# Expert routing: shorter candidate lists for the product-key top-16, a new way to decode their positions, and four heads per trip

A Trainium2 kernel in Tile, reviewed for correctness before it was run.

## The reference

~~~python
import math
import jax, jax.numpy as jnp
from jax import lax
import numpy as np
D_MODEL = 2048
BATCH = 1
SEQ = 512
DEPTH = 1
CHUNK = 64
N_META = 16
Q_BLOCK = 128
EPS = 1e-6
NEG_BIG = -1e30
MLA_HEADS = 8
Q_LORA = 512
KV_LORA = 512
NOPE_DIM = 128
ROPE_DIM = 64
V_DIM = 128
ROPE_THETA = 10000.0
SB_HEADS = 8
SB_HEAD_DIM = 128
A_WIDTH = MLA_HEADS * V_DIM
B_WIDTH = SB_HEADS * SB_HEAD_DIM
IN_SPLITS = (Q_LORA, KV_LORA, ROPE_DIM, B_WIDTH, B_WIDTH, B_WIDTH, D_MODEL, D_MODEL)
IN_COLS = sum(IN_SPLITS)
PEER_HEADS = 8
PEER_NKEYS = 128
PEER_N_EXPERTS = PEER_NKEYS * PEER_NKEYS
PEER_TOPK = 16
PEER_QDIM = 256
PEER_HALF = PEER_QDIM // 2
PEER_BLOCK = 128
kernel_name = "hybrid_mla_stickbreaking_peer_block"
def _rmsnorm(x, g):
    xf = x.astype(jnp.float32)
    out = xf * lax.rsqrt(jnp.mean(xf * xf, axis=-1, keepdims=True) + EPS)
    return (out * g.astype(jnp.float32)).astype(x.dtype)
def _rope(x, cos, sin):
    xf = x.astype(jnp.float32)
    x1, x2 = xf[..., : ROPE_DIM // 2], xf[..., ROPE_DIM // 2:]
    return jnp.concatenate([x1 * cos - x2 * sin, x1 * sin + x2 * cos], axis=-1).astype(x.dtype)
def _to_blocks(a, nb):
    return jnp.moveaxis(a.reshape(a.shape[0], nb, Q_BLOCK, *a.shape[2:]), 1, 0)
def _from_blocks(a):
    a = jnp.moveaxis(a, 0, 1)
    return a.reshape(a.shape[0], a.shape[1] * a.shape[2], *a.shape[3:])
def _mla_attention(q_nope, q_rope, k_nope, k_rope, v, chunk_id):
    nb = q_nope.shape[1] // Q_BLOCK
    scale = 1.0 / math.sqrt(NOPE_DIM + ROPE_DIM)
    def block(args):
        qn, qr, cq = args
        s = (jnp.einsum('bqhd,bkhd->bhqk', qn, k_nope)
             + jnp.einsum('bqhr,bkr->bhqk', qr, k_rope)).astype(jnp.float32) * scale
        visible = cq[:, None] >= chunk_id[None, :]
        s = jnp.where(visible, s, NEG_BIG)
        p = jax.nn.softmax(s, axis=-1).astype(v.dtype)
        return jnp.einsum('bhqk,bkhd->bqhd', p, v)
    out = lax.map(block, (_to_blocks(q_nope, nb), _to_blocks(q_rope, nb),
                          chunk_id.reshape(nb, Q_BLOCK)))
    return _from_blocks(out)
def _stick_breaking_attention(q, k, v, pos):
    nb = q.shape[1] // Q_BLOCK
    scale = 1.0 / math.sqrt(SB_HEAD_DIM)
    def block(args):
        qb, pq = args
        z = jnp.einsum('bqhd,bkhd->bhqk', qb, k).astype(jnp.float32) * scale
        strict = pq[:, None] > pos[None, :]
        log_beta = jax.nn.log_sigmoid(z)
        log_1m = jnp.where(strict, jax.nn.log_sigmoid(-z), 0.0)
        cs = jnp.cumsum(log_1m, axis=-1)
        rest = cs[..., -1:] - cs
        a = jnp.where(strict, jnp.exp(log_beta + rest), 0.0).astype(v.dtype)
        return jnp.einsum('bhqk,bkhd->bqhd', a, v)
    out = lax.map(block, (_to_blocks(q, nb), pos.reshape(nb, Q_BLOCK)))
    return _from_blocks(out)
def _peer(xn, w_q, sub_keys, u, v):
    b, lp, d = xn.shape
    n_tok = b * lp
    xt = xn.reshape(n_tok // PEER_BLOCK, PEER_BLOCK, d)
    def block(xb):
        q = (xb @ w_q).reshape(PEER_BLOCK, PEER_HEADS, 2, PEER_HALF)
        s = jnp.einsum('thcd,hcnd->thcn', q, sub_keys).astype(jnp.float32)
        s1, i1 = lax.top_k(s[:, :, 0], PEER_TOPK)
        s2, i2 = lax.top_k(s[:, :, 1], PEER_TOPK)
        cand_s = (s1[..., :, None] + s2[..., None, :]).reshape(PEER_BLOCK, PEER_HEADS, -1)
        cand_i = (i1[..., :, None] * PEER_NKEYS + i2[..., None, :]).reshape(PEER_BLOCK, PEER_HEADS, -1)
        top_s, top_pos = lax.top_k(cand_s, PEER_TOPK)
        idx = jnp.take_along_axis(cand_i, top_pos, axis=-1)
        g = jax.nn.softmax(top_s, axis=-1).reshape(PEER_BLOCK, -1)
        idx = idx.reshape(PEER_BLOCK, -1)
        h = jnp.einsum('tkd,td->tk', u[idx], xb)
        act = (g * jax.nn.gelu(h.astype(jnp.float32), approximate=False)).astype(xb.dtype)
        return jnp.einsum('tk,tkd->td', act, v[idx])
    return lax.map(block, xt).reshape(b, lp, d)
def setup_inputs(seed: int = 0) -> dict:
    key = jax.random.key(seed)
    ks = jax.random.split(key, 20)
    f32 = jnp.float32
    def nrm(k, shape, scale):
        return jax.random.normal(k, shape, f32) * scale
    def gain(k, shape):
        return 1.0 + 0.05 * jax.random.normal(k, shape, f32)
    offsets = jax.random.randint(ks[1], (BATCH, 1), 0, 64) * CHUNK
    positions = (offsets + jnp.arange(SEQ, dtype=jnp.int32)[None, :]).astype(jnp.int32)
    return {
        "x": nrm(ks[0], (BATCH, SEQ, D_MODEL), 1.0),
        "positions": positions,
        "meta_tokens": nrm(ks[2], (N_META, D_MODEL), 1.0),
        "norm_mix_g": gain(ks[3], (DEPTH, D_MODEL)),
        "w_in": nrm(ks[4], (DEPTH, D_MODEL, IN_COLS), D_MODEL ** -0.5),
        "mla_q_norm_g": gain(ks[5], (DEPTH, Q_LORA)),
        "mla_w_uq": nrm(ks[6], (DEPTH, Q_LORA, MLA_HEADS * (NOPE_DIM + ROPE_DIM)), Q_LORA ** -0.5),
        "mla_kv_norm_g": gain(ks[7], (DEPTH, KV_LORA)),
        "mla_w_uk": nrm(ks[8], (DEPTH, KV_LORA, MLA_HEADS * NOPE_DIM), KV_LORA ** -0.5),
        "mla_w_uv": nrm(ks[9], (DEPTH, KV_LORA, MLA_HEADS * V_DIM), KV_LORA ** -0.5),
        "w_branch_a": nrm(ks[10], (DEPTH, A_WIDTH, D_MODEL), A_WIDTH ** -0.5),
        "w_branch_b": nrm(ks[11], (DEPTH, B_WIDTH, D_MODEL), B_WIDTH ** -0.5),
        "w_out": nrm(ks[12], (DEPTH, D_MODEL, D_MODEL), D_MODEL ** -0.5),
        "norm_ffn_g": gain(ks[13], (DEPTH, D_MODEL)),
        "peer_w_q": nrm(ks[14], (DEPTH, D_MODEL, PEER_HEADS * PEER_QDIM), D_MODEL ** -0.5),
        "peer_sub_keys": nrm(ks[15], (DEPTH, PEER_HEADS, 2, PEER_NKEYS, PEER_HALF), PEER_HALF ** -0.5),
        "peer_u": nrm(ks[16], (DEPTH, PEER_N_EXPERTS, D_MODEL), D_MODEL ** -0.5),
        "peer_v": nrm(ks[17], (DEPTH, PEER_N_EXPERTS, D_MODEL), 0.2),
        "final_norm_g": gain(ks[18], (D_MODEL,)),
    }
def reference(x, positions, meta_tokens, norm_mix_g, w_in, mla_q_norm_g, mla_w_uq,
              mla_kv_norm_g, mla_w_uk, mla_w_uv, w_branch_a, w_branch_b, w_out,
              norm_ffn_g, peer_w_q, peer_sub_keys, peer_u, peer_v, final_norm_g):
    b, seq, d = x.shape
    length = seq + N_META
    lp = ((length + Q_BLOCK - 1) // Q_BLOCK) * Q_BLOCK
    n_pad = lp - length
    meta = jnp.broadcast_to(meta_tokens.astype(x.dtype)[None], (b, N_META, d))
    h = jnp.concatenate([meta, x, jnp.zeros((b, n_pad, d), x.dtype)], axis=1)
    idx = jnp.arange(lp, dtype=jnp.int32)
    chunk_id = jnp.where(idx < N_META, 0, 1 + (idx - N_META) // CHUNK)
    rot_pos = jnp.concatenate([
        jnp.broadcast_to(jnp.arange(N_META, dtype=jnp.int32)[None], (b, N_META)),
        N_META + positions,
        jnp.zeros((b, n_pad), jnp.int32)], axis=1)
    inv_freq = ROPE_THETA ** (-jnp.arange(ROPE_DIM // 2, dtype=jnp.float32) / (ROPE_DIM // 2))
    ang = rot_pos.astype(jnp.float32)[..., None] * inv_freq
    cos, sin = jnp.cos(ang), jnp.sin(ang)
    split_at = list(np.cumsum(IN_SPLITS)[:-1])
    for l in range(DEPTH):
        hn = _rmsnorm(h, norm_mix_g[l])
        proj = hn @ w_in[l]
        c_q, c_kv, k_rope, q_sb, k_sb, v_sb, gate_a, gate_b = jnp.split(proj, split_at, axis=-1)
        q = (_rmsnorm(c_q, mla_q_norm_g[l]) @ mla_w_uq[l]).reshape(b, lp, MLA_HEADS, NOPE_DIM + ROPE_DIM)
        q_nope = q[..., :NOPE_DIM]
        q_rope = _rope(q[..., NOPE_DIM:], cos[:, :, None], sin[:, :, None])
        ckv = _rmsnorm(c_kv, mla_kv_norm_g[l])
        k_nope = (ckv @ mla_w_uk[l]).reshape(b, lp, MLA_HEADS, NOPE_DIM)
        v_a = (ckv @ mla_w_uv[l]).reshape(b, lp, MLA_HEADS, V_DIM)
        k_rope = _rope(k_rope, cos, sin)
        y_a = _mla_attention(q_nope, q_rope, k_nope, k_rope, v_a, chunk_id).reshape(b, lp, A_WIDTH)
        y_b = _stick_breaking_attention(
            q_sb.reshape(b, lp, SB_HEADS, SB_HEAD_DIM),
            k_sb.reshape(b, lp, SB_HEADS, SB_HEAD_DIM),
            v_sb.reshape(b, lp, SB_HEADS, SB_HEAD_DIM), idx).reshape(b, lp, B_WIDTH)
        merged = (jax.nn.sigmoid(gate_a) * (y_a @ w_branch_a[l])
                  + jax.nn.sigmoid(gate_b) * (y_b @ w_branch_b[l]))
        h = h + merged @ w_out[l]
        h = h + _peer(_rmsnorm(h, norm_ffn_g[l]), peer_w_q[l], peer_sub_keys[l], peer_u[l], peer_v[l])
    h = _rmsnorm(h, final_norm_g)
    return h[:, N_META:N_META + seq]
_drawn_inputs = setup_inputs
def setup_inputs(seed=0):
    import zlib
    import numpy as np
    out = dict(_drawn_inputs(seed))
    spreads = {}
    factors = {'mla_q_norm_g': 8.0, 'mla_kv_norm_g': 7.213, 'norm_ffn_g': 8.0}
    for name, (base, spread) in spreads.items():
        noise = np.random.default_rng([zlib.crc32(name.encode()), seed]).standard_normal(out[name].shape)
        drawn = base * np.exp(spread * noise) if base else spread * noise
        out[name] = __import__('jax').numpy.asarray(drawn.astype(out[name].dtype))
    for name, factor in factors.items():
        out[name] = (out[name] * factor).astype(out[name].dtype)
    return out
~~~

## The kernel before

This version passed the check below.

Parts that the change does not touch are left out, as marked.

~~~python
import math
from contextlib import ExitStack
import numpy as np
import concourse.bass as bass
import concourse.tile as tile
from concourse import mybir
F32 = mybir.dt.float32
F32R = mybir.dt.float32r
BF16 = mybir.dt.bfloat16
I32 = mybir.dt.int32
U32 = mybir.dt.uint32
AF = mybir.ActivationFunctionType
ALU = mybir.AluOpType
AX = mybir.AxisListType
PSUM = bass.MemoryType.PSUM
DRAM = bass.MemoryType.DRAM
NOSYNC = mybir.DependencyInfo(mybir.DependencyClass.NoSync, mybir.DependencyReason.DATA)
SYNC = mybir.DependencyInfo(mybir.DependencyClass.Sync, mybir.DependencyReason.DATA)
P = 128
D = 2048
KC = D // P
SEQ = 512
META = 16
LEN = SEQ + META
EPS = 1e-6
NEG = -1e30
H = 8
QL = 512
ROPE = 64
NK = 128
NE = NK * NK
TOPK = 16
TA = SEQ - P
NB = 42
RB = P // NB
PB, KB = NB * RB, -(-P // RB)
ND = TA - NB
NT = 3
GRP = 4
TB = 32
NBT = -(-ND // TB)
QM, QS = 3, 5
NG = NK // GRP
STAY = (6, 7)
STEPS = [[(g, q) for q in ((0, 1, 2) if i % 2 == 0 else (3, 4, 5)) for g in (i - 1, i) if 0 <= g < NG] +
         [(i, q) for q in STAY if i < NG] for i in range(NG + 1)]
BLOCKS = [b for step in STEPS for b in step]
assert len(set(BLOCKS)) == len(BLOCKS) == 8 * NG
IN_SPLITS = (512, 512, 64, 1024, 1024, 1024, D, D)
OFFS = np.cumsum((0,) + IN_SPLITS)
CONST = {}
MIXER_CONST = ("tri", "perm", "neg", "qlo", "negrow", "freq", "sign", "halfpi")
def _constants():
    p = np.arange(P)
    cols = {
        "ident": np.eye(P),
        "ones": np.ones((P, P)),
        "tri": (p[:, None] >= p[None, :]),
        "perm": (p[:, None] == (p[None, :] ^ 32)),
        "neg": np.where(p[None, :] <= p[:, None], NEG, 0.0),
        "qlo": np.where(p[None, :] < 64, 1.0, 0.0) * np.ones((P, 1)),
        "negrow": np.full((P, 64), NEG),
        "freq": (10000.0 ** (-((p % 32) / 32.0)))[:, None],
        "sign": np.where(p % 64 < 32, -1.0, 1.0)[:, None],
        "iota": np.arange(TOPK)[None, :] * np.ones((P, 1)),
        "sel": (p[:, None] // RB == np.arange(NB)[None, :]),
        "eps": np.full((P, 1), EPS),
# ... lines 68 to 70 left out
    for part in range(2):
        arrs, o = [], 0
        for k, v in cols.items():
            if (k in MIXER_CONST) == bool(part):
# ... lines 75 to 77 left out
                arrs.append(v)
        out.append(np.ascontiguousarray(np.concatenate(arrs, axis=1)))
    return out
CONST_ARR = _constants()
GAINS = {"mix": (0, 16), "q": (16, 20), "kv": (20, 24), "ffn": (24, 40), "fin": (40, 56)}
FRONT = []
# ... lines 84 to 104 left out
FIDX = {n: i for i, n in enumerate(FRONT)}
def _layout(x, positions, meta_tokens, norm_mix_g, w_in, mla_q_norm_g, mla_w_uq, mla_kv_norm_g,
# ... lines 107 to 117 left out
    def tile_of(name, m, hf):
# ... lines 119 to 123 left out
        if name == "kr":
            w = w_in[:, OFFS[2]:OFFS[3]]
            return half(np.concatenate([w, w], axis=1), hf)
        if name in ("uq", "uqr", "uk"):
            if name == "uk":
# ... lines 129 to 131 left out
            else:
                w = [np.concatenate([w_uq[:, hh * 192 + P:(hh + 1) * 192]
                                     for hh in (4 * m + 2 * j, 4 * m + 2 * j + 1)], axis=1)
                     for j in range(2)]
            return np.concatenate([blk(a) for a in w], axis=1)
        if name == "uv":
            w = w_uv[:, m * 512:(m + 1) * 512].reshape(2, 2, P, 512)[hf]
# ... lines 139 to 151 left out
    front = np.empty((len(FRONT), P, 1024), np.float32)
    for i, n in enumerate(FRONT):
        front[i] = tile_of(*n)
    ut = u.reshape(NK, NK, 2, 8, P).transpose(0, 2, 4, 3, 1).reshape(NK * 2, P, 1024)
    vb = v.reshape(NG, GRP, P, 8, 256).transpose(0, 3, 2, 1, 4).reshape(NG, 8, P, 1024)
    vb = np.stack([vb[b] for b in BLOCKS])
    xt = np.concatenate([f(meta_tokens), f(x)[0]], axis=0).T.reshape(KC, P, LEN)
    pos = np.concatenate([np.arange(META, dtype=np.int32), f(positions)[0].astype(np.int32)])
    gains = np.concatenate([f(g).reshape(-1, P).T for g in
                            (norm_mix_g, mla_q_norm_g, mla_kv_norm_g, norm_ffn_g, final_norm_g)], axis=1)
    c = np.ascontiguousarray
    return {"front": front, "ut": c(ut), "vb": c(vb), "u": c(u), "v": c(v), "xt": c(xt),
            "pos": c(pos[None]), "gains": c(gains), "const": CONST_ARR[0], "const_m": CONST_ARR[1],
            "iota": c(np.broadcast_to(np.arange(P, dtype=np.float32), (P, P)))}
def _two_pi_pieces(scale):
    out, rest = [], 2.0 * math.pi * scale
# ... lines 168 to 173 left out
def body(tc, nc, a, dbg=None):
    V, S, T, G, SP = nc.vector, nc.scalar, nc.tensor, nc.gpsimd, nc.sync
    top = ExitStack()
    cp = top.enter_context(tc.tile_pool(name="const", bufs=1, side="left"))
    wp = top.enter_context(tc.tile_pool(name="weights", bufs=3, side="left"))
    pp = top.enter_context(tc.tile_pool(name="psum", bufs=8, space=PSUM))
    dp = top.enter_context(tc.tile_pool(name="dram", bufs=1, space=DRAM))
    def ps_tile(name="ps"):
        return pp.tile([P, 512], F32, name=name, tag="ps")
    more = {"n": 0, "pool": None, "of": (4, (1,))}
    def raw_half():
        return wp.tile([P, 1024], F32, name="wr", tag="wr", bufs=4)
    def wtile(src, eng=None, parts=False):
        more["n"] += 1
        extra = more["pool"] is not None and more["n"] % more["of"][0] in more["of"][1]
        w_ = more["pool"] if extra else wp
        raw = raw_half()
        hi = w_.tile([P, 1024], F32R, name="wh", tag="wh")
        lo = w_.tile([P, 1024], F32R, name="wl", tag="wl")
# ... lines 193 to 212 left out
    def ln_exp(after=None):
        ins = S.preload_act_table_set("natural_log_exp_and_others")
        if after is not None:
            tc.add_manual_dep(ins.ins, after.ins.name, NOSYNC, reason="after the last function of another set")
    ln_exp()
    gn = cp.tile([P, 56], F32, name="gn")
    SP.dma_start(gn, a["gains"])
    csts = [cp.tile([P, CONST_ARR[0].shape[1]], F32, name="cst")]
    def C(k):
        return csts[CONST[k][0]][:, CONST[k][1]:CONST[k][2]]
    def gain(k):
        return gn[:, GAINS[k][0]:GAINS[k][1]]
    ident, ones = C("ident"), C("ones")
    gates = dp.tile([2, KC, P, SEQ], F32, name="gates")
    ht_d = dp.tile([KC, P, SEQ], F32, name="ht_d")
    gwb_d = dp.tile([NB, RB * KB], F32, name="gwb_d")
    eob_d = dp.tile([NB, RB * KB], I32, name="eob_d")
    h_d = dp.tile([NG, P, GRP, ND], F32, name="h_d")
    g_d = dp.tile([NG, P, NBT, GRP, TB], F32, name="g_d")
    def rstd(out, ssq, n, dim, pool, tags=("rs_v", "rs_r", "rs_t"), bufs=None):
        w = n // (2 if n > 512 else 1)
        for c0 in range(0, n, w):
            ps = ps_tile()
            T.matmul(ps[:, :w], ones, ssq[:, c0:c0 + w], start=True, stop=True)
            v = pool.tile([P, 512], F32, name="rs_v", tag=tags[0], bufs=bufs)
            r0 = pool.tile([P, 512], F32, name="rs_r", tag=tags[1], bufs=bufs)
            t = pool.tile([P, 512], F32, name="rs_t", tag=tags[2], bufs=bufs)
            v, r0, t = v[:, :w], r0[:, :w], t[:, :w]
            S.activation(t, ps[:, :w], AF.Ln, scale=1.0 / dim, bias=C("eps"))
            V.tensor_scalar(v, ps[:, :w], 1.0 / dim, EPS, ALU.mult, ALU.add)
            S.activation(r0, t, AF.Exp, scale=-0.5)
            V.tensor_mul(t, r0, r0)
            V.tensor_mul(t, t, v)
            V.tensor_scalar(t, t, -0.5, 1.5, ALU.mult, ALU.add)
            V.tensor_mul(out[:, c0:c0 + w], r0, t)
    mixer = ExitStack()
    mp = mixer.enter_context(tc.tile_pool(name="mixer", bufs=1, side="left"))
    csts.append(mp.tile([P, CONST_ARR[1].shape[1]], F32, name="cst_m"))
    tri_r = mp.tile([P, P], F32R, name="tri_r")
    ones_r = mp.tile([P, P], F32R, name="ones_r")
    bf = mp.tile([P, 3 * P + 64], BF16, name="bf")
    ident_b, neg_b, qlo_b, negrow_b = bf[:, :P], bf[:, P:2 * P], bf[:1, 2 * P:3 * P], bf[:1, 3 * P:]
    cos_t = mp.tile([P, LEN], F32, name="cos_t")
    sin_t = mp.tile([P, LEN], F32, name="sin_t")
    cqs = mp.tile([P, 4, SEQ], F32, name="cqs")
    ckvs = mp.tile([P, 4, LEN], F32, name="ckvs")
    krs = mp.tile([P, LEN], F32, name="krs")
    yb = mp.tile([P, H, SEQ], F32, name="yb")
    stage = ExitStack()
    xp = stage.enter_context(tc.tile_pool(name="x", bufs=1, side="right"))
    xh = xp.tile([P, KC, LEN], F32R, name="xh")
    xl = xp.tile([P, KC, LEN], F32R, name="xl")
    rx = xp.tile([P, LEN], F32, name="rx")
    ssx = xp.tile([P, LEN], F32, name="ssx")
    QC = [(META, SEQ)]
    KCOLS = [(0, 264), (264, 264)]
    def proj(name, m, cols):
# ... lines 270 to 278 left out
        return pss
    first = [ps_tile(), ps_tile()]
    with tc.tile_pool(name="load", bufs=3, side="right") as lp:
        def load_x(c):
            raw = lp.tile([P, LEN], F32, name="raw", bufs=KC)
            SP.dma_start(raw, a["xt"][c])
            more["xh"] = S.activation(xh[:, c], raw, AF.Copy, scale=gain("mix")[:, c:c + 1])
            more["xl"] = V.scalar_tensor_tensor(xl[:, c], raw, gain("mix")[:, c:c + 1], xh[:, c].bitcast(F32),
                                   ALU.mult, ALU.subtract)
            raws.append(raw)
        raws = []
        for hf in range(2):
# ... lines 291 to 299 left out
            for k in range(8):
                s, kk = slice(k * P, (k + 1) * P), 8 * hf + k
                for ps, (wh, wl, _) in zip(first, ws):
                    mm3(ps, wh[:, s], wl[:, s], xh[:, kk, META:], xl[:, kk, META:], kk == 0, kk == KC - 1)
        third = proj("cq", 2, QC)
        for c, raw in enumerate(raws):
            sq = S.activation(ssx if c == 0 else raw, raw, AF.Square)
            tc.add_manual_dep(sq.ins, more["xh"].ins.name, NOSYNC, reason="after the parts")
            if c:
                add = V.tensor_add(ssx, ssx, raw)
                tc.add_manual_dep(add.ins, more["xl"].ins.name, NOSYNC, reason="after the parts")
    SP.dma_start(csts[0], a["const"])
    SP.dma_start(csts[1], a["const_m"])
    V.tensor_copy(tri_r, C("tri"))
    V.tensor_copy(ones_r, ones)
    V.tensor_copy(bf[:, :P], ident)
    V.tensor_copy(bf[:, P:2 * P], C("neg"))
    V.tensor_copy(bf[:, 2 * P:3 * P], C("qlo"))
    V.tensor_copy(bf[:, 3 * P:], C("negrow"))
    ap_ = stage.enter_context(tc.tile_pool(name="sba", bufs=1, side="right"))
# ... lines 320 to 324 left out
    def lora_sum(raw, n, tag):
        ssq = ap_.tile([P, LEN], F32, name="lssq", tag=tag, bufs=1)[:, :n]
        for m in range(4):
            if m == 0:
                G.tensor_mul(ssq, raw[:, m], raw[:, m])
            else:
                sq = ap_.tile([P, LEN], F32, name="lsq", tag="ex", bufs=1)[:, :n]
# ... lines 332 to 334 left out
    def lora_norm(raw, ssq, n, gk):
        r = ap_.tile([P, LEN], F32, name="lr", tag="ex", bufs=1)[:, :n]
        rstd(r, ssq, n, QL, ap_, ("spl", "vh", "vl"))
        for m in range(4):
            V.scalar_tensor_tensor(raw[:, m], raw[:, m], gain(gk)[:, m:m + 1], r, ALU.mult, ALU.mult)
    pss = [first[:1], first[1:], third, proj("cq", 3, QC)]
    rstd(rx, ssx, LEN, D, ap_, ("spl", "vh", "vl"))
# ... lines 342 to 348 left out
    SO = (0, 512, 912, 1184, 1328, 1344)
    SN = (512, 400, 272, 144, 16)
    SJ = (0, 112, 240, 368, 496)
    SG = ((0, (0,)), (512, (1,)), (912, (2, 3, 4)))
    kh = ap_.tile([P, 640], F32R, name="kh")
    kl = ap_.tile([P, 640], F32R, name="kl")
    vr = ap_.tile([P, 640], F32, name="vr")
# ... lines 356 to 360 left out
    def sb_q(h):
        qh = ap_.tile([P, SEQ], F32R, name="qh", bufs=2)
        ql = ap_.tile([P, SEQ], F32R, name="ql", bufs=2)
# ... lines 364 to 367 left out
    def sb_k(h):
        kraw = ap_.tile([P, 1344], F32, name="kraw", tag="ex")[:, :LEN]
# ... lines 370 to 373 left out
    def sb_vt(h):
        vh = ap_.tile([P, 5, P], F32R, name="vh")
        vl = ap_.tile([P, 5, P], F32R, name="vl")
# ... lines 377 to 383 left out
    def sb_z(h):
        qh, ql = qhl.pop(h)
        zs = ap_.tile([P, 1344], F32, name="zs")
        ex = ap_.tile([P, 1344], F32, name="ex")
        sph = ap_.tile([P, 1344], F32R, name="sph")
        spl = ap_.tile([P, 1344], F32R, name="spl")
# ... lines 390 to 409 left out
        rsh = ap_.tile([P, 832], F32R, name="rsh")
        rsl = ap_.tile([P, 832], F32R, name="rsl")
# ... lines 412 to 414 left out
    def sb_c(h):
# ... lines 416 to 432 left out
        ah = ap_.tile([P, 1344], F32R, name="ah", tag="sph")
        al = ap_.tile([P, 1344], F32R, name="al", tag="spl")
# ... lines 435 to 449 left out
    def gate(n):
        for _ in range(n):
            m, gi = gate_todo.pop(0)
            gt = ap_.tile([P, SEQ], F32, name="gt", bufs=2)
            ev = evac(gt, proj(("ga", "gb")[gi], m, QC), QC)
            S.dma_start(gates[gi, m], gt)
    def rotary():
        pi_ = ap_.tile([P, LEN], I32, name="pi_", tag="zs", bufs=1)
        ang = ap_.tile([P, LEN], F32, name="ang", tag="ex", bufs=1)
        k1 = ap_.tile([P, LEN], F32, name="k1", tag="sph", bufs=1)
        k0 = ap_.tile([P, LEN], F32, name="k0", tag="spl", bufs=1)
# ... lines 461 to 511 left out
    yp = yap.enter_context(tc.tile_pool(name="ya", bufs=1, side="right", reuse_waits="tile"))
    ya = yp.tile([P, H, SEQ], F32, name="ya")
    stage = ExitStack()
    lp = stage.enter_context(tc.tile_pool(name="mla", bufs=1, side="right", reuse_waits="tile"))
    cqh = lp.tile([P, 4, SEQ], F32R, name="cqh")
    cql = lp.tile([P, 4, SEQ], F32R, name="cql")
    ckh = lp.tile([P, 4, LEN], F32R, name="ckh")
    ckl = lp.tile([P, 4, LEN], F32R, name="ckl")
    krh = lp.tile([P, LEN], F32R, name="krh")
    krl = lp.tile([P, LEN], F32R, name="krl")
# ... lines 522 to 524 left out
    def rope(dh, dl, raw, cols):
        for c0, n in cols:
# ... lines 527 to 529 left out
            t1 = lp.tile([P, SEQ], F32, name="t1", bufs=1)[:, :n]
            t2 = lp.tile([P, SEQ], F32, name="t2", bufs=1)[:, :n]
# ... lines 532 to 535 left out
    def values(hf):
        vnh = lp.tile([P, 5, 512], F32R, name="vnh")
        vnl = lp.tile([P, 5, 512], F32R, name="vnl")
# ... lines 539 to 560 left out
    PO = (0, 144, 416, 816, 1344)
    def mla_r(hf):
        w = front("uqr", hf)
        for j in range(2):
            (ps,) = lora(w, j, cqh, cql, [(0, SEQ)])
            raw = lp.tile([P, SEQ], F32, name="qrr", bufs=2)
            S.activation(raw, ps, AF.Copy)
            qr[2 * hf + j] = raw
    def mla_rope(hp):
        rh = lp.tile([P, SEQ], F32R, name="rh", bufs=2)
        rl = lp.tile([P, SEQ], F32R, name="rl", bufs=2)
        rope(rh, rl, qr[hp], QC)
        qr[hp] = (rh, rl)
    def mla_p(h):
# ... lines 575 to 577 left out
        qnh = lp.tile([P, SEQ], F32R, name="qnh", bufs=2)
        qnl = lp.tile([P, SEQ], F32R, name="qnl", bufs=2)
        knh = lp.tile([P, LEN], F32R, name="knh", bufs=2)
        knl = lp.tile([P, LEN], F32R, name="knl", bufs=2)
        (ps,) = lora(qk["w"][0], hj, cqh, cql, [(0, SEQ)])
        split(qnh, qnl, ps)
        yield
        for ps, (c0, n) in zip(lora(qk["w"][1], hj, ckh, ckl, KCOLS), KCOLS):
            split(knh[:, c0:c0 + n], knl[:, c0:c0 + n], ps[:, :n])
        qk[h] = (qnh, qnl, knh, knl)
        yield
    def mla_s(h):
        qnh, qnl, knh, knl = qk.pop(h)
        rh, rl = qr[h // 2]
        rs = slice(h % 2 * ROPE, (h % 2 + 1) * ROPE)
        pt = lp.tile([P, PO[4]], F32, name="pt", bufs=2)
        for i in range(4):
# ... lines 595 to 597 left out
            mx = lp.tile([P, 2], F32, name="mx", bufs=2)
            sm = lp.tile([P, 2], F32, name="sm", bufs=2)
            nb = lp.tile([P, 1], F32, name="nb", bufs=2)
            pss = []
            for pi, (c0, n) in enumerate(parts):
                ps = ps_tile()
                ks = slice(c0, c0 + n)
# ... lines 605 to 607 left out
                mm3(ps[:, :n], rh[rs, qs], rl[rs, qs], krh[rs, ks], krl[rs, ks], False, True)
                V.reduce_max(mx[:, pi:pi + 1], ps[:, :n], axis=AX.X)
                pss.append(ps)
            if len(parts) > 1:
                V.tensor_tensor(mx[:, :1], mx[:, :1], mx[:, 1:], ALU.max)
            V.tensor_scalar(nb, mx[:, :1], -at_scale, None, ALU.mult)
            o = PO[i]
            for pi, (c0, n) in enumerate(parts):
                S.activation(pt[:, o + c0:o + c0 + n], pss[pi][:, :n], AF.Exp, bias=nb, scale=at_scale,
                             accum_out=sm[:, pi:pi + 1])
            if len(parts) > 1:
                V.tensor_add(sm[:, :1], sm[:, :1], sm[:, 1:])
            V.reciprocal(sm[:, :1], sm[:, :1])
            V.tensor_scalar(pt[:, o:o + nk], pt[:, o:o + nk], sm[:, :1], None, ALU.mult)
            if i == 3:
                pts[h] = pt
            yield
    def mla_y(h):
        pt = pts.pop(h)
# ... lines 627 to 629 left out
        for b in (0, 4, 1, 2, 3, None):
            new = None
            if b is not None:
# ... lines 633 to 637 left out
                th = lp.tile([P, SEQ], F32R, name="th", bufs=2)
                tl_ = lp.tile([P, SEQ], F32R, name="tl_", bufs=2)
                split(th[:r, :n], tl_[:r, :n], ps[:r, :n])
                new = (b, i0, r, n, th, tl_)
            yield
            if pend is not None:
                b, i0, r, n, th, tl_ = pend
# ... lines 645 to 676 left out
    sp2 = stage.enter_context(tc.tile_pool(name="branch", bufs=1, side="right"))
    ys = []
    for n, y in (("a", ya), ("b", yb)):
        yh_ = sp2.tile([P, H, SEQ], F32R, name=f"yh_{n}")
        yl_ = sp2.tile([P, H, SEQ], F32R, name=f"yl_{n}")
# ... lines 682 to 686 left out
    bp = merge.enter_context(tc.tile_pool(name="merge", bufs=1, side="left"))
    mgh = bp.tile([P, KC, SEQ], F32R, name="mgh")
    mgl = bp.tile([P, KC, SEQ], F32R, name="mgl")
    for m in range(KC):
        acc = []
        for name, yh_, yl_, gi in (("wa", *ys[0], 0), ("wb", *ys[1], 1)):
            gt = sp2.tile([P, SEQ], F32, name="g2", bufs=4)
# ... lines 694 to 707 left out
    xp_ = top.enter_context(tc.tile_pool(name="natural", bufs=1, side="right"))
    xg = xp_.tile([P, D], F32, name="xg")
    xgb = xp_.tile([P, D], F32, name="xgb")
    hgp = hgs.enter_context(tc.tile_pool(name="hg", bufs=1, side="right"))
    hgh = hgp.tile([P, KC, SEQ], F32R, name="hgh")
    hgl = hgp.tile([P, KC, SEQ], F32R, name="hgl")
    rh_ = hgp.tile([P, SEQ], F32, name="rh_")
    gr_last = hgp.tile([P, 2, P], F32, name="gr_last")
    rcol = hgp.tile([P, 1], F32, name="rcol")
    rcolb = hgp.tile([P, 1], F32, name="rcolb")
    with tc.tile_pool(name="outp", bufs=2, side="right") as op:
        late = []
        def natural(m, gr):
            pt_ = ps_tile()
            for j, (x_, w) in enumerate(((xg, P), (xgb, PB))):
                T.transpose(pt_[:w, j * P:(j + 1) * P], gr[:, j, :w], ident)
                S.activation(x_[:w, m * P:(m + 1) * P], pt_[:w, j * P:(j + 1) * P], AF.Copy)
        for m in range(KC):
            xr = op.tile([P, SEQ], F32, name="xr", bufs=3)
# ... lines 727 to 737 left out
            if m == KC - 1:
                sq = op.tile([P, SEQ], F32, name="hsq")
                S.activation(sq, xr, AF.Square)
                V.tensor_add(rh_, rh_, sq)
            S.activation(hgh[:, m], xr, AF.Copy, scale=gm)
            V.scalar_tensor_tensor(hgl[:, m], xr, gm, hgh[:, m].bitcast(F32), ALU.mult, ALU.subtract)
            if m < KC - 1:
                sq = rh_ if m == 0 else op.tile([P, SEQ], F32, name="hsq")
# ... lines 746 to 748 left out
            gr = op.tile([P, 2, P], F32, name="gr") if m < KC - 1 else gr_last
            V.tensor_scalar(gr[:, 0], xr[:, TA:], gm, None, ALU.mult)
            V.tensor_scalar(gr[:, 1, :PB].rearrange("p (t r) -> p t r", r=RB),
                            xr[:, ND:TA, None].to_broadcast([P, NB, RB]), gm, None, ALU.mult)
            late.append((m, gr))
            if m:
# ... lines 755 to 760 left out
    rp = rt.enter_context(tc.tile_pool(name="routes", bufs=1, side="left"))
    act = rp.tile([P, P], F32, name="act")
    gw_all = rp.tile([P, 4, P], F32, name="gw_all")
    eo = rp.tile([P, P], I32, name="eo")
    actb = rp.tile([P, KB], F32, name="actb")
    gwb = rp.tile([P, KB], F32, name="gwb")
    eob = rp.tile([P, KB], I32, name="eob")
    stage = ExitStack()
    rk = stage.enter_context(tc.tile_pool(name="rank", bufs=1, side="right"))
    v1 = rk.tile([P, 4, 16, TOPK], F32, name="v1")
    i1 = rk.tile([P, 4, 16, TOPK], U32, name="i1")
    def top16(vals, idx, src, n):
        wk = rk.tile([P, n], F32, name="wk", tag=f"wk{n}")
# ... lines 774 to 777 left out
        V.max_index(idx[:, 8:], vals[:, 8:], wk)
    iota = C("iota")
    sh2 = [P, H, TOPK]
    er = rk.tile([P, P], I32, name="er")
    keys = {}
    def spread_rows():
        b0 = ND - (NT - 1) * P
        nil = rk.tile([NB, RB * KB - P], F32, name="nil")
# ... lines 786 to 793 left out
    def route(ti, n, pool):
        shp = [P, n, TOPK, TOPK]
        tv = pool.tile([P, H, TOPK], F32, name="tv", bufs=1)
        ef = keys[ti] = pool.tile([P, 2, H, TOPK], F32, name="ef", bufs=1)
        for h0 in range(0, H, n):
            hs = slice(2 * h0, 2 * (h0 + n))
            vv, ii = (t[:, ti, hs].rearrange("p (h c) k -> p h c k", c=2) for t in (v1, i1))
            i1f = pool.tile([P, n, 2, TOPK], F32, name="i1f", bufs=1)
            V.tensor_copy(i1f, ii)
            cand = pool.tile([P, n, TOPK, TOPK], F32, name="cand", bufs=1)
            V.tensor_tensor(cand, vv[:, :, 0, :, None].to_broadcast(shp), vv[:, :, 1, None, :].to_broadcast(shp), ALU.add)
            yield
            tp = pool.tile([P, n, TOPK], U32, name="tp", bufs=1)
            for h in range(n):
                top16(tv[:, h0 + h], tp[:, h], cand[:, h].rearrange("p a b -> p (a b)"), 256)
                yield
            for c, (op_, arg) in enumerate(((ALU.logical_shift_right, 4), (ALU.bitwise_and, 15))):
                pu = pool.tile([P, n, TOPK], U32, name="pu", bufs=1)
                pf = pool.tile([P, n, TOPK], F32, name="pf", bufs=1)
                V.tensor_scalar(pu, tp, arg, None, op_)
                V.tensor_copy(pf, pu)
                oh = pool.tile([P, n, TOPK, TOPK], F32, name="oh", tag="cand", bufs=1)
                V.tensor_tensor(oh, pf[:, :, :, None].to_broadcast(shp), iota[:, None, None, :].to_broadcast(shp), ALU.is_equal)
                yield
                V.tensor_tensor(oh, oh, i1f[:, :, c, None, :].to_broadcast(shp), ALU.mult)
                yield
                V.reduce_sum(ef[:, c, h0:h0 + n], oh, axis=AX.X)
                yield
        e_ = pool.tile([P, H, TOPK], F32, name="e_", bufs=1)
        V.scalar_tensor_tensor(e_, ef[:, 0], float(NK), ef[:, 1], ALU.mult, ALU.add)
        ev = e_.rearrange("p h k -> p (h k)")
        if ti == 3:
            V.tensor_copy(eo, ev)
        gw = gw_all[:, ti].rearrange("p (h k) -> p h k", k=TOPK)
        V.tensor_tensor(gw, tv, tv[:, :, :1].to_broadcast(sh2), ALU.subtract)
        S.activation(gw, gw, AF.Exp)
        sm = pool.tile([P, H], F32, name="gsum", bufs=1)
        V.reduce_sum(sm, gw, axis=AX.X)
        V.reciprocal(sm, sm)
        V.tensor_tensor(gw, gw, sm[:, :, None].to_broadcast(sh2), ALU.mult)
        if ti == NT - 1:
            V.tensor_copy(er, ev)
    early = route(3, 2, rk)
    with tc.tile_pool(name="score", bufs=2, side="left") as sp_, \
            tc.tile_pool(name="normed", bufs=8, side="right") as xn:
        raws = []
        def raw_in():
            t = xn.tile([P, ND], F32, name="xn")
# ... lines 842 to 844 left out
        def scores(hc, qh, ql):
            ps = ps_tile()
            skh, skl = sk["now"]
            s = slice(hc % 8 * P, (hc % 8 + 1) * P)
            for ti in range(4):
                t = slice(ti * P, (ti + 1) * P)
                mm3(ps[:, t], qh[:, t], ql[:, t], skh[:, s], skl[:, s], True, True)
            sc = sp_.tile([P, 4, NK], F32, name="sc")
            S.activation(sc, ps.rearrange("p (t n) -> p t n", n=NK), AF.Copy)
            for ti in (3, 2, 0, 1):
                top16(v1[:, ti, hc], i1[:, ti, hc], sc[:, ti], NK)
            if hc % 4 == 3:
                for _ in range(9):
                    next(early, None)
        late = []
        wq = {(0, hf): front("wq", 0, hf, G if hf else V) for hf in range(2)}
        for _ in range(8):
            raw_in()
        for hc in range(16):
# ... lines 864 to 872 left out
            qh = sp_.tile([P, SEQ], F32R, name="pqh")
            ql = sp_.tile([P, SEQ], F32R, name="pql")
            qf = sp_.tile([P, SEQ], F32, name="qf")
            if hc == 0:
                for hf in range(2):
                    wq[1, hf] = front("wq", 1, hf)
                for m in range(KC):
                    V.scalar_tensor_tensor(raws[m], raws[m], gain("ffn")[:, m:m + 1], rh_[:, :ND], ALU.mult, ALU.mult)
                    split(hgh[:, m, :ND], hgl[:, m, :ND], raws[m])
                    if len(raws) < KC:
# ... lines 883 to 889 left out
            if hc == 1:
                pt_ = ps_tile()
                rr = sp_.tile([P, 4, NK], F32, name="sc")[:, 0]
                V.tensor_copy(rr[:, :PB].rearrange("p (t r) -> p t r", r=RB), rh_[:, ND:TA, None].to_broadcast([P, NB, RB]))
                T.transpose(pt_[:, :P], rh_[:, TA:], ident)
                T.transpose(pt_[:PB, P:2 * P], rr[:, :PB], ident)
# ... lines 896 to 899 left out
            if hc % 8 == 0:
                wr_ = raw_half()
                skh = sp_.tile([P, 1024], F32R, name="skh", bufs=1)
                skl = sp_.tile([P, 1024], F32R, name="skl", bufs=1)
# ... lines 904 to 907 left out
    vi = rt.enter_context(tc.tile_pool(name="vi", bufs=2, side="left"))
    def hin_tile():
        return vi.tile([P, D], F32, name="hin", tag="hin")[:, :GRP * ND].rearrange("p (j t) -> p j t", t=ND)
    rw = rt.enter_context(tc.tile_pool(name="rows", bufs=2, side="left"))
    up = stage.enter_context(tc.tile_pool(name="up", bufs=2, side="left"))
    gb = {}
    iota_f = raw_half()[:, :P]
    SP.dma_start(iota_f, a["iota"])
    iota_b = gr_last[:, 0].bitcast(BF16).rearrange("p (k t) -> p k t", t=2)
    S.activation(iota_b, iota_f[:, :, None].to_broadcast([P, P, 2]), AF.Copy)
    keys_b = gr_last[:, 1].bitcast(BF16).rearrange("p (c t) -> p c t", c=2)
    more_oh = up.tile([P, 2, P, 2], BF16, name="more_oh", bufs=1)
    ohs = list(rh_.bitcast(BF16).rearrange("p (i c k t) -> p i c k t", i=2, c=2, t=2)[:, i] for i in range(2)) + [more_oh]
    wos = up.tile([P, 2, 2, P, 2], BF16, name="wos", bufs=1)
    last = up.tile([P, 3, P, 2], BF16, name="last", bufs=1)
    last_b = up.tile([P, P], BF16, name="last_b", bufs=1)
    wt = up.tile([P, 2, P], F32, name="wt", bufs=1)
    def after_gelu(ins):
        if "gelu" in more:
            tc.add_manual_dep(ins.ins, more["gelu"].ins.name, NOSYNC, reason="not before its block")
    def gates_of(ti):
        ef = keys[ti]
        ps = ps_tile()
        for j, src in enumerate((ef[:, 0].rearrange("p h k -> p (h k)"), ef[:, 1].rearrange("p h k -> p (h k)"),
                                 gw_all[:, ti])):
            T.transpose(ps[:, j * P:(j + 1) * P], src, ident)
        S.activation(keys_b, ps[:, :2 * P].rearrange("p (c t) -> p c t", c=2), AF.Copy)
# ... lines 935 to 940 left out
        V.tensor_sub(last_b, rest, wt[:, 1])
        yield
        n = min(P, ND - ti * P)
        bank = None
        for p in range(n // 2 + 2):
# ... lines 946 to 951 left out
            if p < n // 2:
                V.tensor_tensor(ohs[p % 3], keys_b[:, :, None, t0:t0 + 2].to_broadcast([P, 2, P, 2]),
                                iota_b[:, None].to_broadcast([P, 2, P, 2]), ALU.is_equal)
                V.tensor_tensor(last[:, p % 3], ohs[p % 3][:, 0], last_b[:, None, t0:t0 + 2].to_broadcast([P, P, 2]), ALU.mult)
            yield
            gate_out()
            if p > 1:
                if p % 2 == 0:
                    bank = ps_tile()
                for t in range(2):
                    o = ((p - 2) % 2 * 2 + t) * P
                    for c, x in enumerate((last[:, (p - 2) % 3, :, t], wos[:, p % 2, 1, :, t], wos[:, p % 2, 0, :, t])):
                        T.matmul(bank[:, o:o + P], ohs[(p - 2) % 3][:, 1, :, t], x, start=c == 0, stop=c == 2)
                if p % 2 or p == n // 2 + 1:
                    p0 = (p - 2) // 2 * 4
                    banks.append((bank, ti * P + p0, min(4, n - p0)))
    banks = []
    gs = {"sent": 0, "done": 0, "pool": None, "gated": False, "six": None}
    def gate_out(hold=3):
        for _ in range(min(2, len(banks))):
# ... lines 972 to 975 left out
            if o == 0:
                gb["now"] = [vi.tile([P, NK // 2, TB], F32, name="gb", tag="gin") for _ in range(2)]
                if ND - tok < TB:
                    for half in gb["now"]:
                        G.memset(half[:, :, ND - tok:], 0.0)
            for hf, half in enumerate(gb["now"]):
                after_gelu(S.activation(half[:, :, o:o + w].rearrange("p i t -> p t i"),
                                        ps.rearrange("p (t f i) -> p f t i", t=4, f=2)[:, hf, :w], AF.Copy))
# ... lines 984 to 989 left out
    def routing():
        for ti in (2, 0, 1):
            yield from route(ti, 2, rk)
            routed.append(ti)
            while routed:
                yield
    def gating():
        for _ in range(NT):
            while not routed:
                yield
            g_ = gates_of(routed[0])
            next(g_)
            routed.pop()
            yield
            yield from g_
        while banks:
            gate_out(1)
            yield
        gs["gated"] = True
    for _ in early:
        pass
    steps, gate_steps = routing(), gating()
    NR = P + KB
    todo = [("u", k) for k in range(NR)] + [("v", k) for k in range(NR)]
    NU = NR + 4
    PACE = (2, 14, 60, 124, NK - 0.5), (0, 10, 72, 169.5, NU)
    PACE_V = (0, 64, 484), (0, 17, 2 * NR - NU)
    OWN = 166
    yv, yvb = xg, xgb
    rows = {}
    def send():
# ... lines 1021 to 1028 left out
        if tag != "rows":
            row = vi.tile([P, D], F32, name="row", tag=tag)
        elif gs["pool"] is not None and n % 3 == 0:
            row = gs["pool"].tile([P, D], F32, name="row", bufs=1)
        else:
            row = rw.tile([P, D], F32, name="row")
        idx = eo[:, k:k + 1] if k < P else eob[:, k - P:k - P + 1]
        G.indirect_dma_start(out=row, out_offset=None, in_=a[src],
                             in_offset=bass.IndirectOffsetOnAxis(ap=idx, axis=0))
        rows[n] = row
        gs["sent"] += 1
    def row_step(mark, lead):
# ... lines 1041 to 1046 left out
        if src == "u":
            ins = V.scalar_tensor_tensor(row, row, 1.0, x, ALU.mult, ALU.mult, accum_out=w)
        elif k in (0, P):
            ins = V.tensor_scalar(y, row, w, None, ALU.mult)
        else:
            ins = V.scalar_tensor_tensor(y, row, w, y, ALU.mult, ALU.add)
        tc.add_manual_dep(ins.ins, mark.ins.name, NOSYNC, reason="keeps the gathers spread")
        gs["done"] += 1
# ... lines 1055 to 1060 left out
    def group_g(g):
        gt = vi.tile([P, D], F32, name="gin", tag="gin")[:, :NBT * GRP * TB]
# ... lines 1063 to 1081 left out
    more["pool"] = stage.enter_context(tc.tile_pool(name="weights_u", bufs=1, side="left"))
    for e in range(NK):
# ... lines 1084 to 1102 left out
        hb = up.tile([P, ND], F32, name="hb")
        more["gelu"] = S.activation(hb, ps[:, :ND], AF.Gelu)
        S.dma_start(h_d[g][:, e % GRP], hb)
        if e == NK - 2:
            gated(*held[0])
            parts = {0: [vi.tile([P, D], F32R, name=x, tag=t)[:, :GRP * ND].rearrange("p (j t) -> p j t", t=ND)
# ... lines 1109 to 1113 left out
    assert gs["done"] == NU
    more["pool"] = None
    stage.close()
    hgs.close()
    fin = ExitStack()
    ap2 = fin.enter_context(tc.tile_pool(name="acc", bufs=1, side="right", reuse_waits="tile"))
    vp = fin.enter_context(tc.tile_pool(name="vp", bufs=2, side="left", reuse_waits="tile"))
    more["of"] = 4, (0,)
    more["pool"] = fin.enter_context(tc.tile_pool(name="weights_v", bufs=1, side="left", reuse_waits="tile"))
    acc = ap2.tile([P, KC, SEQ], F32, name="acc")
    def group_split(g):
        parts[g] = [vp.tile([P, GRP, ND], F32R, name=x, bufs=3) for x in ("vah", "val")]
        split(*parts[g], held.pop(g)[0])
    n = 0
    gs["pool"] = vp
    ssf = ap2.tile([P, SEQ], F32, name="ssf")
    rf = ap2.tile([P, SEQ], F32, name="rf")
    def fin_add(c, t0, t1, first):
        t = slice(t0, t1)
        sq = ssf if first else vp.tile([P, SEQ], F32, name="fsq", bufs=1)
        S.activation(sq[:, t], acc[:, c, t], AF.Square)
        if not first:
            V.tensor_add(ssf[:, t], ssf[:, t], sq[:, t])
    def fin_out(t0, t1):
        rstd(rf[:, t0:t1], ssf[:, t0:t1], t1 - t0, D, vp, bufs=1)
        for c0, n in ((0, 1), (1, 2), (3, 3), (6, 3), (9, 3), (12, 2), (14, 1), (15, 1)):
            for c in range(c0, c0 + n):
                V.scalar_tensor_tensor(acc[:, c, t0:t1], acc[:, c, t0:t1], gain("fin")[:, c:c + 1],
                                       rf[:, t0:t1], ALU.mult, ALU.mult)
            SP.dma_start(a["out"][c0:c0 + n, :, t0:t1].rearrange("k p t -> p k t"), acc[:, c0:c0 + n, t0:t1])
    banks_of, begun, done = {}, {STAY[0] * 2 + c for c in range(4)} | set(range(6, 12)), []
    def residual(c, dst, t):
        ld = S.dma_start(dst, ht_d[c][:, t])
        tc.add_manual_dep(ld.ins, more["last"].ins.name, NOSYNC, reason="keeps the loads spread")
    RES = {2: 6, 3: 7, 4: 8, 5: 9, 7: 10, 8: 11}
    at = 0
    for i, step in enumerate(STEPS):
# ... lines 1151 to 1167 left out
        for qi, (g, q8) in enumerate(step):
# ... lines 1169 to 1174 left out
            if qi == 0 and 3 <= i < 9:
                hres = vp.tile([P, ND], F32, name="hres", bufs=1)
# ... lines 1177 to 1186 left out
            for dc in range(2):
                c = q8 * 2 + dc
                goes_on = c in banks_of
                stays = g < NG - 1 and (q8 in STAY or (g + 1, q8) in step)
                ps = banks_of.pop(c) if goes_on else ps_tile()
                ah, al = parts[g]
# ... lines 1193 to 1199 left out
                elif c not in begun:
                    begun.add(c)
                    mark = V.tensor_copy(acc[:, c, :ND], ps[:, :ND])
                else:
# ... lines 1204 to 1217 left out
def kernel(**inputs):
    import concourse.bacc as bacc
    from concourse.bass_utils import run_bass_kernel_spmd
    arrays = _layout(**inputs)
    nc = bacc.Bacc("TRN2", target_bir_lowering=False, num_devices=1)
    aps = {k: nc.dram_tensor(k, v.shape, mybir.dt.from_np(v.dtype), kind="ExternalInput").ap()
           for k, v in arrays.items()}
    aps["out"] = nc.dram_tensor("out", (KC, P, SEQ), F32, kind="ExternalOutput").ap()
# ... lines 1226 to 1231 left out
~~~

## The change

The routing step picks the 16 best sums from two sorted lists of 16. A pair at ranks (a, b) can only be chosen if (a+1)(b+1) is at most 16, so the 256 candidates shrink to 112: four rows of 16 and twelve rows of 4. Positions are decoded by comparing them with each row's first position and summing steps of the first key list, while the second key comes from the low bits. With the shorter lists, `route` handles four heads per trip in scratch of about the same size, which saves VectorE work.

~~~diff
--- before.py
+++ after.py
@@ -62,8 +62,9 @@
         "negrow": np.full((P, 64), NEG),
         "freq": (10000.0 ** (-((p % 32) / 32.0)))[:, None],
         "sign": np.where(p % 64 < 32, -1.0, 1.0)[:, None],
         "iota": np.arange(TOPK)[None, :] * np.ones((P, 1)),
+        "first": np.where(np.arange(TOPK) < 4, 16 * np.arange(TOPK), 48 + 4 * np.arange(TOPK))[None, :] * np.ones((P, 1)),
         "sel": (p[:, None] // RB == np.arange(NB)[None, :]),
         "eps": np.full((P, 1), EPS),
         "halfpi": np.full((P, 1), math.pi / 2),
     }
@@ -791,35 +792,51 @@
         SP.dma_start(gwb_d[:, :P], gw_all[b0:, NT - 1])
         SP.dma_start(eob[:PB], eob_d.rearrange("t (r k) -> (t r) k", r=RB))
         SP.dma_start(gwb[:PB], gwb_d.rearrange("t (r k) -> (t r) k", r=RB))
     def route(ti, n, pool):
-        shp = [P, n, TOPK, TOPK]
+        shp = [P, 2, TOPK, TOPK]
         tv = pool.tile([P, H, TOPK], F32, name="tv", bufs=1)
         ef = keys[ti] = pool.tile([P, 2, H, TOPK], F32, name="ef", bufs=1)
         for h0 in range(0, H, n):
             hs = slice(2 * h0, 2 * (h0 + n))
             vv, ii = (t[:, ti, hs].rearrange("p (h c) k -> p h c k", c=2) for t in (v1, i1))
             i1f = pool.tile([P, n, 2, TOPK], F32, name="i1f", bufs=1)
             V.tensor_copy(i1f, ii)
-            cand = pool.tile([P, n, TOPK, TOPK], F32, name="cand", bufs=1)
-            V.tensor_tensor(cand, vv[:, :, 0, :, None].to_broadcast(shp), vv[:, :, 1, None, :].to_broadcast(shp), ALU.add)
+            cand = pool.tile([P, 512], F32, name="cand", bufs=1)[:, :n * 112].rearrange("p (h x) -> p h x", x=112)
+            for x0, a0, na, nb in ((0, 0, 4, 16), (64, 4, 12, 4)):
+                V.tensor_tensor(cand[:, :, x0:x0 + na * nb].rearrange("p h (a b) -> p h a b", b=nb),
+                                vv[:, :, 0, a0:a0 + na, None].to_broadcast([P, n, na, nb]),
+                                vv[:, :, 1, None, :nb].to_broadcast([P, n, na, nb]), ALU.add)
+            step = pool.tile([P, n, TOPK], F32, name="step", bufs=1)
+            V.tensor_copy(step[:, :, :1], i1f[:, :, 0, :1])
+            V.tensor_sub(step[:, :, 1:], i1f[:, :, 0, 1:], i1f[:, :, 0, :TOPK - 1])
             yield
             tp = pool.tile([P, n, TOPK], U32, name="tp", bufs=1)
             for h in range(n):
-                top16(tv[:, h0 + h], tp[:, h], cand[:, h].rearrange("p a b -> p (a b)"), 256)
+                top16(tv[:, h0 + h], tp[:, h], cand[:, h], 112)
                 yield
-            for c, (op_, arg) in enumerate(((ALU.logical_shift_right, 4), (ALU.bitwise_and, 15))):
-                pu = pool.tile([P, n, TOPK], U32, name="pu", bufs=1)
-                pf = pool.tile([P, n, TOPK], F32, name="pf", bufs=1)
-                V.tensor_scalar(pu, tp, arg, None, op_)
-                V.tensor_copy(pf, pu)
-                oh = pool.tile([P, n, TOPK, TOPK], F32, name="oh", tag="cand", bufs=1)
-                V.tensor_tensor(oh, pf[:, :, :, None].to_broadcast(shp), iota[:, None, None, :].to_broadcast(shp), ALU.is_equal)
-                yield
-                V.tensor_tensor(oh, oh, i1f[:, :, c, None, :].to_broadcast(shp), ALU.mult)
-                yield
-                V.reduce_sum(ef[:, c, h0:h0 + n], oh, axis=AX.X)
-                yield
+            pf, pb = (pool.tile([P, n, TOPK], F32, name=x, bufs=1) for x in ("pf", "pb"))
+            tmp = pool.tile([P, 512], F32, name="tmp", tag="cand", bufs=1)[:, :2 * n * TOPK]
+            tmp = tmp.rearrange("p (c h k) -> p c h k", c=2, k=TOPK)
+            pu, p12 = tmp[:, 0].bitcast(U32), tmp[:, 1]
+            V.tensor_copy(pf, tp)
+            V.tensor_scalar(pu, tp, 15, None, ALU.bitwise_and)
+            V.tensor_copy(pb, pu)
+            V.tensor_scalar(pu, tp, 12, None, ALU.bitwise_and)
+            V.tensor_copy(p12, pu)
+            V.scalar_tensor_tensor(p12, pf, 64.0, p12, ALU.is_ge, ALU.mult)
+            V.tensor_sub(pb, pb, p12)
+            yield
+            for c, (place, table, op_) in enumerate(((pf, C("first"), ALU.is_ge), (pb, iota, ALU.is_equal))):
+                for h in range(0, n, 2):
+                    oh = pool.tile([P, 512], F32, name="oh", tag="cand", bufs=1).rearrange("p (h k a) -> p h k a", h=2, k=TOPK)
+                    key = step[:, h:h + 2] if c == 0 else i1f[:, h:h + 2, 1]
+                    V.tensor_tensor(oh, place[:, h:h + 2, :, None].to_broadcast(shp), table[:, None, None, :].to_broadcast(shp), op_)
+                    yield
+                    V.tensor_tensor(oh, oh, key[:, :, None, :].to_broadcast(shp), ALU.mult)
+                    yield
+                    V.reduce_sum(ef[:, c, h0 + h:h0 + h + 2], oh, axis=AX.X)
+                    yield
         e_ = pool.tile([P, H, TOPK], F32, name="e_", bufs=1)
         V.scalar_tensor_tensor(e_, ef[:, 0], float(NK), ef[:, 1], ALU.mult, ALU.add)
         ev = e_.rearrange("p h k -> p (h k)")
         if ti == 3:
@@ -832,9 +849,9 @@
         V.reciprocal(sm, sm)
         V.tensor_tensor(gw, gw, sm[:, :, None].to_broadcast(sh2), ALU.mult)
         if ti == NT - 1:
             V.tensor_copy(er, ev)
-    early = route(3, 2, rk)
+    early = route(3, 4, rk)
     with tc.tile_pool(name="score", bufs=2, side="left") as sp_, \
             tc.tile_pool(name="normed", bufs=8, side="right") as xn:
         raws = []
         def raw_in():
@@ -988,9 +1005,9 @@
                                     half[:, q * NK // 4:(q + 1) * NK // 4].rearrange("p (g j) t -> p g (j t)", j=GRP))
     routed = []
     def routing():
         for ti in (2, 0, 1):
-            yield from route(ti, 2, rk)
+            yield from route(ti, 4, rk)
             routed.append(ti)
             while routed:
                 yield
     def gating():
~~~

## The check

The check is the build for the chip, then a run in the instruction-level simulator with its race detector on. The run must end, and the outputs must be finite and agree with the reference within bounds. The ways it can end:

A. it passes
B. a data race: two accesses to the same memory (SBUF, PSUM or DRAM) that nothing orders, a PSUM bank conflict among them
C. a semaphore race: a wait that different increments can meet, or an increment or clear that is not ordered with a wait and can change what the wait sees
D. deadlock or hang: instructions wait on each other for ever, whether the build finds the cycle, the simulator stops, or the run times out
E. NaN or inf turns up in an output or on the way
F. wrong values: finite, but they differ from the reference by more than the check allows
G. a read of memory that was never written or still holds another tile's data, or an access out of bounds
H. the build refuses the kernel: no space, an operand or instruction that the hardware rules do not allow, or a check of the builder such as low-precision accumulation
I. the chip stops the program with an error

## The review, before the run

**Candidate set.** For a ≥ 4, (a+1)(b+1) ≤ 16 needs b ≤ 2, and `nb = 4` covers that. Rows a < 4 keep all 16 columns. The 64 + 48 = 112 entries contain every possible winner. Only exact ties could be ordered differently. Safe.

**Decoding.** `first` is 0, 16, 32, 48, then 48 + 4a = 64, 68, … 108, which matches the layout. The `is_ge` mask times `step` telescopes to `i1f[a]`, exact in fp32 for small integers. For x ≥ 64, `pb` becomes (x & 15) − (x & 12) = x & 3. Safe.

**Shapes.** `cand` uses 4·112 = 448 of 512 columns and `tmp` uses 128. Each `oh` is [P, 2, 16, 16], the shape the old code used. `step` and `i1f` slices match their broadcasts. Safe.

**Slots.** `cand`, `tmp` and each `oh` share tag `cand` with one buffer. Each has its last access before the next is first written, all on VectorE in code order. There is no slot cycle.

**Space.**
- `rank` loses `wk256` (1024 B) and `pu` (128 B).
- It gains `wk112` (448), `step` (256), `pb` (256) and growth in `i1f` (256), `tp` (128) and `pf` (128), a net of +320 B.
- The constants gain 64 B.
- The expert phase comes to about 212,576 B and the MLA phase to about 212,672 B.
- The Trainium skill, page "SBUF — State Buffer", gives about 208 KiB usable, or 212,992 B. Tight, but it fits on the visible tiles.

**PSUM, DMA and semaphores.** The change adds no matmul, no DMA and no hand-written semaphore. The extra constant columns ride on the existing `a["const"]` load.

**Interleaving with `scores`: the place that deserves the least trust.** `early = route(3, 4, rk)` is a generator that `scores` advances:

`if hc % 4 == 3: for _ in range(9): next(early, None)`

The change leaves these lines alone.

Before, n = 2. A trip read `hs = slice(2 * h0, 2 * (h0 + n))`, four half-lists, and had 1 + 2 + 6 = 9 yields. The call at hc = 3 therefore consumed half-lists 0..3, just written by `top16(v1[:, ti, hc], i1[:, ti, hc], …)`. The call at hc = 7 consumed 4..7, and so on.

Now n = 4. A trip reads eight half-lists and has 1 + 4 + 1 + 2·2·3 = 18 yields, so it spans two calls of nine. Its reads sit at the front, before the first yield:
- `V.tensor_copy(i1f, ii)` reads `i1[:, 3, 0:8]`.
- The two `cand` additions read `v1[:, 3, 0:8]`.

This happens at hc = 3, when only half-lists 0..3 exist. Entries 4..7 of `v1` and `i1` are written at hc = 4..7, later in code order. Dependency tracking cannot help, because a read traced before its writer is ordered before it. The second trip repeats the fault at hc = 11: it reads 8..15 while 12..15 are missing.

`v1` and `i1` have their slots from hc = 0, but those bytes have not been written for this tile. The `rank` pool starts 85,056 B from the right edge. Earlier stages (`sba`, `mla`) reached well past that, so the unwritten part most likely still holds an earlier tile's data, and the simulator refuses such a read. Were it let through, heads 2, 3, 6 and 7 of token tile 3 would get garbage keys. Those flow through `eo` into the indirect gathers as row indices.

The later calls from `routing()` run after all sixteen half-lists exist, so tiles 2, 0 and 1 are fine. Reading at `hc % 8 == 7` with 18 steps would restore the order.

Chances: A 4%, B 1%, C 0%, D 1%, E 5%, F 6%, G 78%, H 5%, I 0%.

Forecast: G

## The result

The version read memory that it had not written, or went out of bounds.

~~~text
RuntimeError: Attempt to read data for sbuf tensor i1_10688 (id: 1180) accessed memory that's potentially conflicting with
  - xr_10440 (line 727, 
~~~

## The repair

A later version passed the same check. Against the failing version:

~~~diff
--- before.py
+++ after.py
@@ -793,34 +793,34 @@
         SP.dma_start(eob[:PB], eob_d.rearrange("t (r k) -> (t r) k", r=RB))
         SP.dma_start(gwb[:PB], gwb_d.rearrange("t (r k) -> (t r) k", r=RB))
     def route(ti, n, pool):
         shp = [P, 2, TOPK, TOPK]
         tv = pool.tile([P, H, TOPK], F32, name="tv", bufs=1)
         ef = keys[ti] = pool.tile([P, 2, H, TOPK], F32, name="ef", bufs=1)
         for h0 in range(0, H, n):
             hs = slice(2 * h0, 2 * (h0 + n))
             vv, ii = (t[:, ti, hs].rearrange("p (h c) k -> p h c k", c=2) for t in (v1, i1))
-            i1f = pool.tile([P, n, 2, TOPK], F32, name="i1f", bufs=1)
+            i1f = pool.tile([P, 4, 2, TOPK], F32, name="i1f", bufs=1)[:, :n]
             V.tensor_copy(i1f, ii)
             cand = pool.tile([P, 512], F32, name="cand", bufs=1)[:, :n * 112].rearrange("p (h x) -> p h x", x=112)
             for x0, a0, na, nb in ((0, 0, 4, 16), (64, 4, 12, 4)):
                 V.tensor_tensor(cand[:, :, x0:x0 + na * nb].rearrange("p h (a b) -> p h a b", b=nb),
                                 vv[:, :, 0, a0:a0 + na, None].to_broadcast([P, n, na, nb]),
                                 vv[:, :, 1, None, :nb].to_broadcast([P, n, na, nb]), ALU.add)
-            step = pool.tile([P, n, TOPK], F32, name="step", bufs=1)
+            step = pool.tile([P, 4, TOPK], F32, name="step", bufs=1)[:, :n]
             V.tensor_copy(step[:, :, :1], i1f[:, :, 0, :1])
             V.tensor_sub(step[:, :, 1:], i1f[:, :, 0, 1:], i1f[:, :, 0, :TOPK - 1])
             yield
-            tp = pool.tile([P, n, TOPK], U32, name="tp", bufs=1)
+            tp = pool.tile([P, 4, TOPK], U32, name="tp", bufs=1)[:, :n]
             for h in range(n):
                 top16(tv[:, h0 + h], tp[:, h], cand[:, h], 112)
                 yield
-            pf, pb = (pool.tile([P, n, TOPK], F32, name=x, bufs=1) for x in ("pf", "pb"))
+            pf, pb = (pool.tile([P, 4, TOPK], F32, name=x, bufs=1)[:, :n] for x in ("pf", "pb"))
             tmp = pool.tile([P, 512], F32, name="tmp", tag="cand", bufs=1)[:, :2 * n * TOPK]
             tmp = tmp.rearrange("p (c h k) -> p c h k", c=2, k=TOPK)
             pu, p12 = tmp[:, 0].bitcast(U32), tmp[:, 1]
             V.tensor_copy(pf, tp)
             V.tensor_scalar(pu, tp, 15, None, ALU.bitwise_and)
             V.tensor_copy(pb, pu)
             V.tensor_scalar(pu, tp, 12, None, ALU.bitwise_and)
             V.tensor_copy(p12, pu)
             V.scalar_tensor_tensor(p12, pf, 64.0, p12, ALU.is_ge, ALU.mult)
@@ -844,19 +844,19 @@
         gw = gw_all[:, ti].rearrange("p (h k) -> p h k", k=TOPK)
         V.tensor_tensor(gw, tv, tv[:, :, :1].to_broadcast(sh2), ALU.subtract)
         S.activation(gw, gw, AF.Exp)
         sm = pool.tile([P, H], F32, name="gsum", bufs=1)
         V.reduce_sum(sm, gw, axis=AX.X)
         V.reciprocal(sm, sm)
         V.tensor_tensor(gw, gw, sm[:, :, None].to_broadcast(sh2), ALU.mult)
         if ti == NT - 1:
             V.tensor_copy(er, ev)
-    early = route(3, 4, rk)
+    early = route(3, 2, rk)
     with tc.tile_pool(name="score", bufs=2, side="left") as sp_, \
             tc.tile_pool(name="normed", bufs=8, side="right") as xn:
         raws = []
         def raw_in():
             t = xn.tile([P, ND], F32, name="xn")
             G.dma_start(t, ht_d[len(raws)][:, :ND])
             raws.append(t)
         sk = {}
         def scores(hc, qh, ql):
@@ -865,19 +865,19 @@
             s = slice(hc % 8 * P, (hc % 8 + 1) * P)
             for ti in range(4):
                 t = slice(ti * P, (ti + 1) * P)
                 mm3(ps[:, t], qh[:, t], ql[:, t], skh[:, s], skl[:, s], True, True)
             sc = sp_.tile([P, 4, NK], F32, name="sc")
             S.activation(sc, ps.rearrange("p (t n) -> p t n", n=NK), AF.Copy)
             for ti in (3, 2, 0, 1):
                 top16(v1[:, ti, hc], i1[:, ti, hc], sc[:, ti], NK)
             if hc % 4 == 3:
-                for _ in range(9):
+                for _ in range(10):
                     next(early, None)
         late = []
         wq = {(0, hf): front("wq", 0, hf, G if hf else V) for hf in range(2)}
         for _ in range(8):
             raw_in()
         for hc in range(16):
             ps = ps_tile()
             for hf in range(2):
                 wh, wl = wq.pop((hc, hf)) if (hc, hf) in wq else front("wq", hc, hf, G if hf else V)
~~~

## Which parts matter

Each of these was run through the same check:

- only the part of the repair at lines 802 to 802 (from `i1f = pool.tile([P, n, 2, TOPK], F32, name="i1f", bufs=1)`) of the failing version: read memory that it had not written, or went out of bounds, as before
- only the part of the repair at lines 809 to 809 (from `step = pool.tile([P, n, TOPK], F32, name="step", bufs=1)`) of the failing version: read memory that it had not written, or went out of bounds, as before
- only the part of the repair at lines 813 to 813 (from `tp = pool.tile([P, n, TOPK], U32, name="tp", bufs=1)`) of the failing version: read memory that it had not written, or went out of bounds, as before
- only the part of the repair at lines 817 to 817 (from `pf, pb = (pool.tile([P, n, TOPK], F32, name=x, bufs=1) for x in ("pf",`) of the failing version: read memory that it had not written, or went out of bounds, as before
- only the part of the repair at lines 853 to 853 (from `early = route(3, 4, rk)`) of the failing version: passed the check
- only the part of the repair at lines 874 to 874 (from `for _ in range(9):`) of the failing version: read memory that it had not written, or went out of bounds, as before

## Why

**The fault.** `early = route(3, 4, rk)` doubled how much each trip of the generator reads. The calls that advance it in `scores` stayed the same: `if hc % 4 == 3:` with `for _ in range(9):` and `next(early, None)`.

A trip takes `hs = slice(2 * h0, 2 * (h0 + n))`. With n = 4 and h0 = 0 that is half-lists 0..7. All reads of `v1` and `i1` stand before the trip's first `yield`, and the first of them is `V.tensor_copy(i1f, ii)`.

`top16(v1[:, ti, hc], i1[:, ti, hc], sc[:, ti], NK)` fills one half-list per call of `scores`. When `early` is first advanced, at hc = 3, only half-lists 0..3 have been filled. The copy therefore reads `i1[:, 3, 4:8]`, whose writers come later in code order. A reader traced before its writer gets no dependency on it.

**The message.** The tile `i1` already had its slot, because earlier `top16` calls had written parts of it. Within a partition, half-lists 4..7 of token tile 3 are bytes 3328 to 3583 of its 4096. The simulator found bytes of the read still belonging to `xr_10440 (line 727, `. That tile comes from the `outp` pool, which was opened on the right above `natural` and `hg` and closed before `rank` was opened there. That `i1` is named rather than `v1` fits the copy of `i1` coming first in the trip.

**Why the step counts looked balanced.** Before the change there were four trips of 1 + 2 + 6 = 9 yields, 36 in all. Afterwards there were two trips of 1 + 4 + 1 + 12 = 18 yields, again 36. Four calls of nine still reach its last yield exactly, but a trip's reads all come at its first step. The second trip would have made the same early read at hc = 11, with half-lists 12..15 missing; the run stopped before that.

**The repair.** The line `early = route(3, 2, rk)` alone passed the check, so it removes the fault. A trip now has 1 + 2 + 1 + 6 = 10 yields, and its reads fall on steps 1, 11, 21 and 31. With nine steps per call those steps occur at hc = 3, 7, 11 and 15, and each finds its four half-lists written. `for _ in early:` drains the remaining four steps and the code after the last yield. This is a cure: every read now follows its writers.

The other parts, each run alone, failed as before:
- `range(10)` makes one trip per call when n = 2. With n = 4 the first step still reads eight half-lists.
- The fixed shapes for `i1f`, `step`, `tp`, `pf` and `pb` give the n = 2 and n = 4 uses of `route` one common tile size. They do not change which half-lists are read.

`routing()` keeps n = 4 in the passing versions. It is built after the `score` block, when all sixteen half-lists exist. Those passes also clear the shortened candidate list and its decoding within the check's bounds.

**Not settled.** The tool text is cut off after `xr`, so other conflicting tiles may have been listed. No time is shown for any version. Keeping n = 4 and advancing 18 steps at `hc % 8 == 7` is not run.

## On a chip

By the code it would do harm: nothing orders the copy and the candidate sums after the later `top16` calls, so stale bytes would enter as scores and keys for heads 2, 3, 6 and 7 of token tile 3. They would reach `eo`, which supplies row indices to `G.indirect_dma_start`, giving wrong rows or indices outside the table. This rests on the code alone; no chip run is shown.

## The review in hindsight

The review named both the cause and the letter. The deciding step was to set the trip's reads against the producer's progress: "This happens at hc = 3, when only half-lists 0..3 exist." It counted the yields of both versions, placed the reads before the first `yield`, and saw that an unchanged call of nine steps now started a trip that needed eight half-lists. It also named the copy of `i1` ahead of the `cand` additions, and the message names `i1`.

There is one small flaw. It expected the stale bytes to come from `sba` and `mla`. The tool names `xr`, from the `outp` pool, which is visible in the code. That pool was opened right after `hgp` on the same side and closed before `rank`, so it was the nearest earlier holder of that space. The verdict did not depend on this.

Its proposed remedy, reading at `hc % 8 == 7` with 18 steps, is not run; the repair returned `early` to two heads per trip instead.

## What to carry to other kernels

When a generator is advanced from inside a producer's loop, a larger batch per trip can move its reads earlier relative to the writes. List which slices each step of each trip reads, and check that each was written before that step in code order. A matching total of steps proves nothing: here both versions had 36. Automatic dependency tracking cannot help a reader that is traced before its writer.
